# A change to a kernel

A Trainium2 kernel in Tile. Each change is traced through the code before it is run; then its result is given, and at the end why.

## The inputs

From the reference program:

~~~python
D_MODEL = 1024
BATCH = 1
SEQ = 512
DEPTH = 1
EPS = 1e-6
POOL_WINDOWS = (2, 4, 8, 16)
POOL_GROUPS = 4
POOL_WIDTH = D_MODEL // 2
POOL_GROUP_DIM = POOL_WIDTH // POOL_GROUPS
DN_HEADS = 8
DN_HEAD_DIM = 128
DN_WIDTH = DN_HEADS * DN_HEAD_DIM
CONV_WIDTH = 4
CHUNK = 64
PEER_HEADS = 8
N_KEYS = 128
N_EXPERTS = N_KEYS * N_KEYS
PEER_TOPK = 16
PEER_HALF = 128
PEER_QUERY_DIM = 2 * PEER_HALF
PEER_BLOCK = 64
SPLIT_POINTS = (
    POOL_WIDTH,
    POOL_WIDTH + 3 * DN_WIDTH,
    POOL_WIDTH + 4 * DN_WIDTH,
    POOL_WIDTH + 4 * DN_WIDTH + DN_HEADS,
    POOL_WIDTH + 4 * DN_WIDTH + 2 * DN_HEADS,
    POOL_WIDTH + 4 * DN_WIDTH + 2 * DN_HEADS + D_MODEL,
)
IN_COLS = POOL_WIDTH + 4 * DN_WIDTH + 2 * DN_HEADS + 2 * D_MODEL
SSD_HEADS = 16
SSD_HEAD_DIM = 64
SSD_INNER = SSD_HEADS * SSD_HEAD_DIM
SSD_GROUPS = 2
SSD_STATE = 128
SSD_CONV = 4
SSD_SCAN_CHUNK = CHUNK
CONV_DIM = SSD_INNER + 2 * SSD_GROUPS * SSD_STATE
SB_HEADS = 16
SB_HEAD_DIM = 64
SB_BLOCK = 128
def setup_inputs(seed=0):
    out = dict(first_inputs(seed))
    for name, value in second_inputs(seed + 1).items():
        if name != "x":
            out[name + "_2"] = value
    return out
def setup_inputs(seed=0):
    import zlib
    import numpy as np
    out = dict(_drawn_inputs(seed))
    spreads = {}
    factors = {'b_gate_2': 8.0, 'conv_b_2': 3.309}
    for name, (base, spread) in spreads.items():
        noise = np.random.default_rng([zlib.crc32(name.encode()), seed]).standard_normal(out[name].shape)
        drawn = base * np.exp(spread * noise) if base else spread * noise
        out[name] = __import__('jax').numpy.asarray(drawn.astype(out[name].dtype))
    for name, factor in factors.items():
        out[name] = (out[name] * factor).astype(out[name].dtype)
    return out
~~~

## The kernel

This version passes the check below. Parts that the changes do not touch are left out, as marked.

~~~python
from collections import deque
from contextlib import ExitStack
import numpy as np
import concourse.bass as bass
import concourse.tile as tile
from concourse import mybir
F32 = mybir.dt.float32
F32R = mybir.dt.float32r
F16 = mybir.dt.float16
BF = mybir.dt.bfloat16
I32 = mybir.dt.int32
U32 = mybir.dt.uint32
AF = mybir.ActivationFunctionType
OP = mybir.AluOpType
AX = mybir.AxisListType
# ... lines 16 to 21 stand in the diff
H1 = 8
TOPK = 16
WINS = (2, 4, 8, 16)
PAIRS = [(a, min(16, 16 // (a + 1))) for a in range(16)]
NCAND = sum(n for _, n in PAIRS)
V_MIX, V_PS, V_CW, V_DNN, V_FFN, V_NPRE = 0, 8, 12, 108, 109, 117
# ... lines 28 to 42 stand in the diff
        self.n += 1
        return f"{s}_{self.n}"
    def dump(self, name, ap):
        if name in self.a:
            self.nc.sync.dma_start(out=self.a[name], in_=ap)
    def spawn(self, gen, delay=0.0, slack=1.5):
# ... lines 49 to 54 stand in the diff
        except StopIteration:
            self.bg.remove(task)
            return False
        task[1] = max(task[1], self.t - task[2]) + d
        return True
    def pump(self):
        if self.nest:
            return
        self.nest = True
        for task in list(self.bg):
            while task[1] <= self.t and self.step(task):
                pass
# ... lines 67 to 72 stand in the diff
                for o in list(self.bg):
                    if o is not task:
                        while o[1] <= self.t and self.step(o):
# ... lines 76 to 82 stand in the diff
            self.pump()
    def mm(self, ps, l, r, **kw):
        n = 1
        for d in r.shape[1:]:
            n *= d
        self.nc.tensor.matmul(ps, l, r, **kw)
        self.t += max(n, 64) * (4 if r.dtype == F32 else 1) / 2400
    def tr(self, ps, src, ident):
        self.nc.tensor.transpose(ps, src, ident)
        self.t += 0.11
    def rsqrt(self, pool, out, v, tag):
        nc = self.nc
        shp = list(v.shape)
# ... lines 96 to 102 left out
    def split(self, src, hi, lo, scale=None):
        nc = self.nc
        if scale is None:
            nc.scalar.copy(hi, src)
            nc.vector.tensor_tensor(lo, src, hi.bitcast(F32), OP.subtract)
        else:
            nc.scalar.activation(hi, src, AF.Copy if isinstance(scale, float) else AF.Identity, scale=scale)
            nc.vector.scalar_tensor_tensor(out=lo, in0=src, scalar=scale, in1=hi.bitcast(F32),
                                           op0=OP.mult, op1=OP.subtract)
    def fetch(self, i):
# ... lines 113 to 117 left out
        if len(src.shape) == 3:
# ... lines 119 to 121 left out
    def part(self, i):
# ... lines 123 to 129 left out
        eng = self.nc.vector if self.l_dve(i) else self.nc.gpsimd
        eng.tensor_tensor(l, raw, h.bitcast(F32), OP.subtract)
        self.parts[i] = (h, l)
        self.fetched[i] = None
        if self.more or any(raw is r for r in self.raw2):
            self.raws.append(raw)
# ... lines 136 to 140 left out
    def slab(self, name, *idx):
        i = self.cur
        self.cur += 1
        self.rec.append((name, idx))
# ... lines 145 to 158 left out
        if len(src.shape) == 3:
            c = src.shape[1]
            return h.rearrange("p (c w) -> p c w", c=c), l.rearrange("p (c w) -> p c w", c=c)
        return h, l
    def mm3(self, ps, terms, mid=None):
# ... lines 164 to 173 left out
    def proj_feat(self, name, idxs, act, consume, bufs=2, mid=None):
# ... lines 175 to 178 left out
        if self.pending:
# ... lines 180 to 182 left out
            pss = [self.pmm.tile([128, 512], F32, name=self.nm("pf"), tag="mm", bufs=bufs) for _ in first]
# ... lines 184 to 234 left out
    def feat(self, src, dh, dl, scale, pool=None):
        def chunk(c):
            ps = (pool or self.pmm).tile([128, 512], F32, name=self.nm("tp"), tag="tp", bufs=2)
# ... lines 238 to 241 left out
    def sumsq_rs(self, src, rs, div, junk):
        nc = self.nc
        ss = self.sm.tile([128, NT], F32, name=self.nm("ss"), tag="ss4", bufs=2)
# ... lines 245 to 257 left out
    def softplus(self, pool, out, x, tag):
        nc = self.nc
        shp = list(x.shape)
        def T():
            return pool.tile(shp, F32, name=self.nm("sp"), tag=tag + str(T.k), bufs=1)
        T.k = 0
# ... lines 264 to 269 left out
        nc.scalar.activation(e, ab, AF.Exp, scale=-1.0)
# ... lines 271 to 280 left out
    def consts(self):
        nc, a = self.nc, self.a
        self.ctx.enter_context(self.tc.manual_schedule())
        cp = self.ctx.enter_context(self.tc.tile_pool(name="consts", bufs=1))
        self.cp = cp
        self.ident = cp.tile([128, 128], F32, name="ident")
# ... lines 287 to 299 left out
        self.ones = cp.tile([128, 128], F32, name="ones")
# ... lines 301 to 314 left out
        self.big = self.ctx.enter_context(self.tc.tile_pool(name="big", bufs=1))
    def block1(self):
        with self.tc.tile_pool(name="block1sm", bufs=1) as self.sm:
            self.block1_()
    def block1_(self):
        nc, a, tc = self.nc, self.a, self.tc
        vec = self.vec
        with ExitStack() as ctx:
            big = self.big
            self.pmm = ctx.enter_context(tc.tile_pool(name="b1ps", bufs=1, space=PSUM))
# ... lines 325 to 351 left out
            self.drain(self.ba)
# ... lines 353 to 374 left out
            self.drain(bg0)
# ... lines 376 to 385 left out
            self.drain(bg1)
# ... lines 387 to 404 left out
            ss = sm.tile([128, NT, 4], F32, name="ssf")
            def put_h(i):
                def f(t, ps):
                    o = h_out[:, t:t + 2, i * 256:i * 256 + 256]
                    nc.vector.tensor_tensor(o, o, ps, OP.add)
                    junk = self.wk.tile([128, 528], F32, name=self.nm("hj"), tag="sg", bufs=4)[:, :256]
                    for k in range(2):
                        nc.scalar.activation(junk, o[:, k, :], AF.Square, accum_out=ss[:, t + k, i:i + 1])
                    if i < 3 or t == 0:
                        return
                    rs = self.rms(ss)
                    for k in range(NT):
                        if k == 2:
                            nc.scalar.activation(hn[:, k, :], h_out[:, k, :], AF.Copy, scale=rs[:, k:k + 1])
                        else:
                            nc.vector.tensor_scalar(hn[:, k, :], h_out[:, k, :], rs[:, k:k + 1], None, op0=OP.mult)
# ... lines 421 to 427 left out
        ps = self.pmm.tile([128, 512], F32, name=self.nm("pn"), tag="sc", bufs=bufs)
# ... lines 429 to 476 left out
    def conv(self, f, ps, base, nf, out_ap, bias=None):
        nc, vec = self.nc, self.vec
        cw = lambda j: vec[:, base + j * nf + f:base + j * nf + f + 1]
        y = self.wk.tile([128, 512], F32, name=self.nm("cy"), tag="cy", bufs=5)
        nc.scalar.activation(y, ps, AF.Identity, scale=cw(3))
# ... lines 482 to 485 left out
        kw = {} if bias is None else dict(bias=bias)
        nc.scalar.activation(out_ap, y if len(out_ap.shape) == 2 else y.rearrange("p (n t) -> p n t", n=NT),
                             AF.Silu, **kw)
    def pool_in(self, xn):
        nc, a, vec = self.nc, self.a, self.vec
        wk = self.wk
# ... lines 492 to 495 left out
        def pool(gi, xa):
# ... lines 497 to 501 left out
            while d < win:
# ... lines 503 to 509 left out
            p = wk.tile([128, 512], F32, name=self.nm("pl"), tag="cy", bufs=5)
# ... lines 511 to 516 left out
            py = self.pmm.tile([128, 512], F32, name=self.nm("py"), tag="tp", bufs=2)
            self.mm(py, pw[:, gi, :], p, start=True, stop=True)
            self.split(py, yh[:, gi, :], yl[:, gi, :], vec[:, V_PS + gi:V_PS + gi + 1])
        def put_x(gi, ps):
# ... lines 521 to 523 left out
            self.pool_last = self.spawn(pool(gi, xa), 0.5)
        self.proj_feat("w_in_t", range(0, 4), xn, put_x)
    def pool_up(self, xn, merged, blocks):
        nc, wk = self.nc, self.wk
        yh, yl = self.yhl
        for i in blocks:
            sg = wk.tile([128, 528], F32, name=self.nm("sga"), tag="sg", bufs=4)[:, :512]
            def put_g(j, ps, sg=sg):
                nc.scalar.activation(sg, ps, AF.Tanh, scale=0.5)
# ... lines 533 to 536 left out
            if self.pool_last in self.bg:
                self.drain(self.pool_last)
            wpl = self.slab("w_pool_t", i // 2)
            for k, sgk in ((i - 1, sg0), (i, sg)):
                ps = self.pmm.tile([128, 512], F32, name=self.nm("pf"), tag="mm", bufs=2)
# ... lines 542 to 547 left out
    def delta_tiles(self, gi):
        big, sm = self.big, self.sm
        HG = 4
        g = {}
        g["qk"] = big.tile([128, HG, NT, 2, 128], F32, name=self.nm("qk"), tag="F")
        ktvs = big.tile([128, 2, NT, HG, 128], F32, name=self.nm("ktvs"), tag="G")
        g["kt"], g["vs"] = ktvs[:, 0], ktvs[:, 1]
        LTAT = big.tile([128, 2, HG, NT, 128], F32, name=self.nm("LTAT"), tag="H")
        g["LT"], g["AT"] = LTAT[:, 0], LTAT[:, 1]
        return g
    def delta_qk(self, gi, g, xn, after=None):
        nc, wk, sm, dn = self.nc, self.wk, self.sm, self.dn
        h0, HG = 4 * gi, 4
# ... lines 561 to 592 stand in the diff
            self.rsqrt(sm, rr, sse, "rtqk")
            nc.vector.tensor_copy(dn["rq"][:, :, h0:h0 + HG], rr[:, 1])
            nk = sm.tile(sh, F32, name=self.nm("nk"), tag="nk", bufs=2)
# ... lines 596 to 602 left out
    def delta_v(self, gi, g, xn):
        nc, wk = self.nc, self.wk
        h0 = 4 * gi
        vs = g["vs"]
        def late(hh, vt):
            yield 6.0
            pv = self.pmm.tile([128, NT, 128], F32, name=self.nm("pv"), tag="tp", bufs=2)
            for n in range(NT):
                self.tr(pv[:, n, :], vt[:, n * 128:(n + 1) * 128], self.ident)
            nc.vector.tensor_tensor(vs[:, :, hh, :], pv, g["nk"][:, :, hh:hh + 1].to_broadcast([128, NT, 128]),
                                    OP.mult)
            g["v"] += 1
        def putv(hh, ps):
            vt = wk.tile([128, 512], F32, name=self.nm("vt"), tag="cy", bufs=5)
            self.conv(16 + h0 + hh, ps, V_CW, 24, vt)
            self.spawn(late(hh, vt))
        self.proj_feat("w_in_t", range(20 + h0, 24 + h0), xn, putv)
    def delta_bg(self, gi, g, zs):
        nc, wk, sm, dn = self.nc, self.wk, self.sm, self.dn
        h0, HG = 4 * gi, 4
        NU = HG * NT
        sh = [128, NT, HG]
        so = sm.tile(sh, F32, name=self.nm("so"), tag="so", bufs=2)
        qk, kt, vs, LT, AT = (g[k] for k in ("qk", "kt", "vs", "LT", "AT"))
        DTs = []
        for hh in range(HG):
            h = h0 + hh
            pd = self.pmm.tile([128, NT, 128], F32, name=self.nm("pd"), tag="sc", bufs=4)
            DT = wk.tile([128, NT, 128], F32, name=self.nm("DT"), tag="DT", bufs=4)
            self.decay(pd, dn["gr"], H1, h, dn["ng"], DT)
            DTs.append(DT)
# ... lines 634 to 637 left out
        for hh in range(HG):
            DT = DTs[hh]
            for n2 in range(2):
                pp = self.pmm.tile([128, 2, 2, 128], F32, name=self.nm("pp"), tag="sc", bufs=4)
                for i in range(2):
                    n = 2 * n2 + i
                    self.mm(pp[:, i], qk[:, hh, n, 0, :], qk[:, hh, n], start=True, stop=True)
# ... lines 645 to 658 left out
        W = wk.tile([4 * NU, 32, 32], F32, name=self.nm("W"), tag="W")
        yield 4.0
        nc.sync.dma_start(out=W, in_=d1)
# ... lines 662 to 666 left out
        for m in range(31):
# ... lines 668 to 670 left out
            nc.vector.tensor_tensor(tmp, V[:, :nj, m:m + 1].to_broadcast(shp),
                                    W[:, m:m + 1, m + 1:].to_broadcast(shp), OP.mult)
# ... lines 673 to 742 left out
        for n in range(NT):
# ... lines 744 to 746 left out
            if n:
                pk = bank("pks")
# ... lines 749 to 766 left out
            nc.vector.tensor_tensor(w, pt, cc[:, n, :, None].to_broadcast([128, HG, 128]), OP.mult)
            if n < NT - 1:
# ... lines 769 to 772 left out
                for hh in range(HG):
                    self.mm(pS[:, hh, :], kt[:, n, hh, :], wd[:, hh, :], start=True, stop=True)
# ... lines 775 to 791 left out
            jk = wk.tile([128, HG, 128], F32, name=self.nm("jk"), tag="cy", bufs=5)
            nc.vector.tensor_tensor(jk, od, od, OP.mult)
            nc.vector.tensor_reduce(out=so[:, n, :], in_=jk, axis=AX.X, op=OP.add)
# ... lines 795 to 803 left out
        for hh in range(HG):
            nc.vector.tensor_tensor(vs[:, :, hh, :], vs[:, :, hh, :],
                                    ro[:, :, hh:hh + 1].to_broadcast([128, NT, 128]), OP.mult)
        while self.zdone < h0 + HG:
            yield 2.0
        yield 5.0
        for hh in range(HG):
            ps = self.pmm.tile([128, 512], F32, name=self.nm("tpo"), tag="sc", bufs=4)
            for t in range(NT):
                self.tr(ps[:, t * 128:(t + 1) * 128], vs[:, t, hh, :], self.ident)
# ... lines 814 to 816 left out
    def peer(self):
        with self.tc.tile_pool(name="peersm", bufs=1) as self.sm:
            self.peer_()
    def peer_(self):
        nc, a, tc, sm, big = self.nc, self.a, self.tc, self.sm, self.big
        h = self.h
        NE = 128
        ND = S - 128
        with ExitStack() as ctx:
            wk = self.wk = ctx.enter_context(tc.tile_pool(name="pwk", bufs=1))
            dr = ctx.enter_context(tc.tile_pool(name="pdr", bufs=1, space=DRAM))
            Gd = dr.tile([ND // 32, 128, 128, 32], F32, name="Gd")
            Ad = dr.tile([NE // 4, 128, 4, ND], F32, name="Ad")
            pmain = ctx.enter_context(tc.tile_pool(name="pps", bufs=1, space=PSUM))
            self.pmm = pmain
            ctx2 = ExitStack()
            self.ptp = ctx2.enter_context(tc.tile_pool(name="pps1", bufs=1, space=PSUM))
            hn = self.hn
            wf = big.tile([128, D], F32, name="wf", tag="A")
            nc.sync.dma_start(out=wf, in_=a["brow"][:, B_FFN:B_FFN + D].to_broadcast([128, D]))
# ... lines 837 to 840 left out
            nc.sync.dma_start(out=self.iota, in_=a["row"][:, R_IOTA:].to_broadcast([128, 128]))
            hnh = big.tile([128, 8, 512], F32R, name="hnh", tag="F")
            hnl = big.tile([128, 8, 512], F32R, name="hnl", tag="G")
            self.pending = self.feat(hn, hnh, hnl, lambda c: self.vec[:, V_FFN + c:V_FFN + c + 1], self.ptp)
            kt = big.tile([128, 2, H1, 128], F32, name="kt", tag="D")
            keys = [kt[:, i] for i in range(2)]
            nc.sync.dma_start(out=keys[0], in_=a["keys1"])
            nc.sync.dma_start(out=keys[1], in_=a["keys2"])
            vi = hn[:, 1:3, :].rearrange("p a (t r f h k) -> p (a t) r f h k", t=2, r=2, f=2, h=H1)
            self.iota8 = sm.tile([128, 128, 8], F16, name="iota8")
            nc.vector.tensor_copy(self.iota8, self.iota[:, :, None].to_broadcast([128, 128, 8]))
# ... lines 852 to 858 stand in the diff
                    for t in range(NT):
                        self.mm(ps[:, hf, t, :], qs[2 * hh + hf][:, t * 128:(t + 1) * 128], keys[hf][:, hh, :],
                                start=True, stop=True)
                return ps
# ... lines 863 to 872 stand in the diff
                    for t in range(NT):
# ... lines 874 to 885 stand in the diff
                    nc.vector.tensor_tensor(hn[:, 0, :], hn[:, 0, :], wf, OP.mult)
                if j % 2 == 0:
                    k = (j // 2) % 6
# ... lines 889 to 894 stand in the diff
                while sel in self.bg:
                    yield 1.0
                for t in (1, 2, 3):
                    yield from self.route(t)
                    yield from self.gates(t, Gd)
            routing = self.spawn(chain())
# ... lines 901 to 907 left out
            n0 = 0
            def stage(mid=None):
                nonlocal n0
                st = wk.tile([128, 4, ND], F32, name=self.nm("st"), tag="st", bufs=2)
                for k in range(4):
                    nc.scalar.activation(st[:, k, :], down(n0 + k), AF.Gelu)
                    if mid and k == 1:
# ... lines 915 to 922 stand in the diff
            gr = big.tile([128, 2, ND // 32, 4, 32], F32, name="gr", tag="H")
            def load_g(dst, ib):
                nc.sync.dma_start(out=dst, in_=Gd[:, :, 4 * ib:4 * ib + 4, :].rearrange("b j i t -> j b i t"))
            def load_s(ib):
                if 4 * ib < n0:
# ... lines 928 to 939 left out
            def up(i, whl, then=None):
                uh, ul = self.slab("up_t", i)
                wh, wl = whl
                for t in range(3):
                    sl = slice(t * 128, t * 128 + 128)
                    for k, (l, r) in enumerate(((wh, uh), (wh, ul), (wl, uh))):
                        for f in range(2):
                            self.mm(ys[t][:, f, :], l[:, sl], r[:, f * 512:(f + 1) * 512],
                                    start=(self.nup == 0 and k == 0), stop=(self.nup == NE - 1 and k == 2))
# ... lines 949 to 951 left out
                if self.nup == NE - 12:
                    self.more = False
                    self.raws = deque(r for r in self.raws if any(r is b for b in self.raw2))
                if self.nup == NE - 4:
                    assert not any(r is xraw[0] for r in self.fetched.values())
                    self.wf = xraw[0]
                    nc.sync.dma_start(out=self.wf, in_=a["brow"][:, B_FIN:B_FIN + D].to_broadcast([128, D]))
# ... lines 959 to 961 left out
            for ib in range(2):
                if n0 < NE:
# ... lines 964 to 967 left out
            py = ctx.enter_context(tc.tile_pool(name="pps2", bufs=1, space=PSUM))
            ys = [py.tile([128, 2, 512], F32, name=f"y{t}") for t in range(1, NT)]
            gf = {}
            def load_f(ib):
                if n0 <= 4 * ib < NE:
                    gf[ib] = wk.tile([128, ND // 32, 4, 32], F32, name=self.nm("gf"), tag="st", bufs=2)
                    load_g(gf[ib], ib)
            load_f(n0 // 4)
# ... lines 976 to 984 left out
            self.pace = ((NE * 18 * 512 + (NE - n0) * 24 * ND) / 2400 - self.pace2) / (256 - self.ngather)
            pend = [staged()]
            for _ in range(3):
                pend.append(staged())
                up(*pend.pop(0))
            for i in range(n0, NE):
# ... lines 991 to 995 left out
                pend.append((i, weigh(at, gf[i // 4][:, :, i % 4, :])))
                up(*pend.pop(0))
                while si < n0 and si * (NE - n0) < (i - n0 + 1) * n0:
                    pend.append(staged())
                    up(*pend.pop(0))
            while si < n0:
                pend.append(staged())
                if si < n0:
                    up(*pend.pop(0))
            *pend, last = pend
            for p in pend:
                up(*p)
            self.drain(gather[0])
# ... lines 1009 to 1015 left out
            up(*last, add)
# ... lines 1017 to 1029 left out
    def route(self, t, head=None):
        nc, wk = self.nc, self.wk
        W = lambda n, shp, dt=F32, b=1: wk.tile(shp, dt, name=self.nm(n), tag=n, bufs=b)
        hs = slice(0, H1) if head is None else slice(head, head + 1)
        heads, nh = range(hs.start, hs.stop), hs.stop - hs.start
        v, ix = self.rv[:, t, :, hs], self.rix[:, t, :, hs]
        src = W("rsrc", [128, 2, 2, 128]).rearrange("p r f (h k) -> p r f h k", h=H1)[:, :, :, hs]
# ... lines 1037 to 1039 left out
        dst = W("cand", [128, 2, H1, NCAND])[:, :, hs]
        bc = lambda x, n: x.to_broadcast([128, 2, nh, n])
# ... lines 1042 to 1045 left out
            o += nb
        d = dst[..., o:o + 6].rearrange("p r h (a b) -> p r h a b", a=3)
        for b_ in range(2):
            nc.vector.tensor_tensor(d[..., b_], src[:, :, 0, :, 5:8], bc(src[:, :, 1, :, b_:b_ + 1], 3), OP.add)
# ... lines 1050 to 1067 stand in the diff
        for i in range(nh):
            for k in range(16):
                eq = W("eq", [128, NCAND], b=2)
# ... lines 1071 to 1079 stand in the diff
        nc.vector.tensor_tensor(gate, gate, gs[:, :, None].to_broadcast(s8), OP.mult)
# ... lines 1081 to 1087 stand in the diff
        W = lambda n, shp, dt=F32, b=1: wk.tile(shp, dt, name=self.nm(n), tag=n, bufs=b)
        i12 = W("rsrc", [128, 2, 2, 128])[:, 0]
        iu = W("pos", [128, 128], U32)
        nc.vector.tensor_scalar(iu, eid, 7, None, op0=OP.logical_shift_right)
# ... lines 1092 to 1098 stand in the diff
        self.tr(ps[:, 2, :], gate.rearrange("p h k -> p (h k)"), self.ident)
        T = W("T16", [128, 4, 128], F16)
        nc.scalar.copy(T[:, 0:2], ps[:, 0:2])
        nc.scalar.activation(T[:, 2], ps[:, 2], AF.Copy, scale=GS)
        yield 2.0
# ... lines 1104 to 1142 stand in the diff
        h = self.h
        ru = self.big.tile([128, 4, D], F32, name="ringu", tag="A")
        rv = self.big.tile([128, 4, D], F32, name="ringv", tag="B")
        act = wk.tile([128, 128], F32, name=self.nm("act"), tag="act")
        wgt = wk.tile([128, 128], F32, name=self.nm("wgt"), tag="wgt")
        items = []
        for hh in range(H1 + 1):
            for k in range(16):
                if hh < H1:
                    items.append((0, 16 * hh + k))
                if hh:
                    items.append((1, 16 * (hh - 1) + k))
        done, nf, self.ngather = [0, 0], 0, 0
        def fetch():
            nonlocal nf
            while (nf < len(items) and items[nf][1] < done[items[nf][0]] + 4
# ... lines 1159 to 1166 left out
        for n, (kind, s) in enumerate(items):
            while nf <= n:
                yield 0.5
                fetch()
            if kind == 0:
                nc.vector.scalar_tensor_tensor(out=hn[:, 3, :], in0=ru[:, s % 4, :], scalar=1.0, in1=hn[:, 0, :],
                                               op0=OP.mult, op1=OP.mult, accum_out=act[:, s:s + 1])
                if s % 16 == 15:
                    sl = slice(s - 15, s + 1)
                    nc.scalar.activation(wgt[:, sl], act[:, sl], AF.Gelu)
                    nc.vector.tensor_tensor(wgt[:, sl], wgt[:, sl], gate[:, s // 16, :], OP.mult)
# ... lines 1178 to 1180 left out
            yield self.pace
            done[kind] = s + 1
            self.ngather += 1
            fetch()
    def widen(self, gw, g, nh):
        nc = self.nc
        nc.vector.memset(gw, 0.0)
        for k in (0, 32):
            nc.vector.tensor_copy(gw[:, :, k:k + nh], g)
    def decay_rows(self, gr, gw, nh, bufs):
        nc = self.nc
        ps = self.pmm.tile([128, 512], F32, name=self.nm("pgr"), tag="sc", bufs=bufs)
        for n in range(NT):
            self.mm(ps[0:32 + nh, n * 128:n * 128 + 128], gw[:, n, :], self.triu, start=True, stop=True)
        nc.scalar.copy(gr[0:32 + nh], ps[0:32 + nh])
        nc.vector.tensor_tensor(gr[32:32 + nh], ps[32:32 + nh], gr[32:32 + nh].bitcast(F32), OP.subtract)
    def decay(self, pd, gr, nh, col, nb, out):
        nc = self.nc
        self.mm(pd, self.identb, self.mnegb[:, None, :].to_broadcast([128, NT, 128]),
                start=True, stop=False, skip_group_check=True)
        self.mm(pd, self.pick[0:32 + nh, col:col + 1].to_broadcast([32 + nh, 128]),
                gr[0:32 + nh].rearrange("p (n i) -> p n i", n=NT), start=False, stop=True, skip_group_check=True)
        for n in range(NT):
            nc.scalar.activation(out[:, n, :], pd[:, n, :], AF.Exp, bias=nb[:, n, col:col + 1])
    def block2(self):
        with self.tc.tile_pool(name="block2sm", bufs=1) as self.sm:
            self.block2_()
    def block2_(self):
# ... lines 1209 to 1212 left out
        with ExitStack() as ctx:
            wk = self.wk = ctx.enter_context(tc.tile_pool(name="swk", bufs=1))
            self.pmm = ctx.enter_context(tc.tile_pool(name="sps", bufs=1, space=PSUM))
# ... lines 1216 to 1222 left out
            late = None
            def turn(src, dst, copy):
                yield 4.5
                pt = self.pmm.tile([128, NT, 128], F32, name=self.nm("ptb"), tag="tp", bufs=2)
                for n in range(NT):
                    self.tr(pt[:, n, :], src[:, n * 128:(n + 1) * 128], self.ident)
# ... lines 1229 to 1237 left out
            def put_xs(f, ps):
# ... lines 1239 to 1241 left out
                late = self.spawn(turn(y, xt[:, :, f * 128:(f + 1) * 128], nc.vector.tensor_copy))
# ... lines 1243 to 1257 left out
            self.drain(norm)
# ... lines 1259 to 1266 left out
        with ExitStack() as ctx:
            wk = self.wk = ctx.enter_context(tc.tile_pool(name="bwk", bufs=1))
            self.pmm = ctx.enter_context(tc.tile_pool(name="bps", bufs=1, space=PSUM))
# ... lines 1270 to 1280 left out
            def qk_slab(f, which, mid):
                def put(j, ps):
                    scale = (0.125, 1.0)[which]
                    T = lambda n, b=1: wk.tile([128, 512], F32R, name=self.nm(n), tag=f"{n}{which}", bufs=b)
# ... lines 1285 to 1349 left out
        with ExitStack() as ctx:
            wk = self.wk = ctx.enter_context(tc.tile_pool(name="cwk", bufs=1))
            self.pmm = ctx.enter_context(tc.tile_pool(name="cps", bufs=1, space=PSUM))
# ... lines 1353 to 1356 left out
            ss = sm.tile([128, NT, 4], F32, name="ss3")
            x2 = self.x2
            def put_o(i):
                def f(t, ps):
                    sl = slice(i * 256, i * 256 + 256)
                    for k in range(2):
                        nc.scalar.activation(junk, ps[:, k, :], AF.Square, accum_out=ss[:, t + k, i:i + 1])
                    nc.vector.tensor_tensor(out[:, t:t + 2, sl], ps,
                                            wpost[:, None, sl].to_broadcast([128, 2, 256]), OP.mult)
                    if i < 3 or t == 0:
                        return
                    rs = self.rms(ss)
                    for k in range(NT):
                        if k == 3:
                            nc.scalar.activation(out[:, k, :], out[:, k, :], AF.Copy, scale=rs[:, k:k + 1])
                            nc.gpsimd.tensor_tensor(out[:, k, :], out[:, k, :], x2[:, k, :], OP.add)
                        else:
                            nc.vector.scalar_tensor_tensor(out=out[:, k, :], in0=out[:, k, :], scalar=rs[:, k:k + 1],
                                                           in1=x2[:, k, :], op0=OP.mult, op1=OP.add)
                        nc.sync.dma_start(out=a["out"][k * 128:(k + 1) * 128, :], in_=out[:, k, :])
# ... lines 1377 to 1384 left out
    def norms2(self, xnh, xnl, xs):
        nc, sm, h = self.nc, self.sm, self.h
        hw, ss = self.hw, self.ss2
        T = lambda n: sm.tile([128, NT], F32, name=n)
# ... lines 1389 to 1399 left out
        def finish():
            yield 12.0
            self.rsqrt(sm, r1, v1, "rt4")
            for t in range(NT):
                nc.vector.tensor_scalar(h[:, t, :], hw[:, t, :], r1[:, t:t + 1], None, op0=OP.mult)
                yield 2.0
# ... lines 1406 to 1408 left out
    def scan_rates(self, xn):
        nc, a, sm, wk = self.nc, self.a, self.sm, self.wk
# ... lines 1411 to 1413 left out
        T = lambda n, dt=F32: sm.tile(sh, dt, name=n)
# ... lines 1415 to 1443 left out
    def scan(self, xt, yt, late):
        while late in self.bg:
            yield 1.0
        nc, wk, r, bc, bt = self.nc, self.wk, self.sr, self.bc, self.bt
# ... lines 1448 to 1507 left out
        ready = None
        weights(0)
        yield 2.0
        for h in range(16):
# ... lines 1512 to 1515 left out
            ready = h, within(h)
            yield 3.0
        apply(*ready)
    def scan_norm(self, task, yt, zt, yf, B8):
        nc, sm = self.nc, self.sm
        while task in self.bg:
            yield 1.0
        s8 = sm.tile([128, NT, 2], F32, name="s8g")
        for t in range(NT):
            nc.vector.tensor_tensor(yt[:, t, :], yt[:, t, :], zt[:, t, :], OP.mult)
            for g in range(2):
                nc.scalar.activation(zt[:, t, g * 512:(g + 1) * 512], yt[:, t, g * 512:(g + 1) * 512], AF.Square,
                                     accum_out=s8[:, t, g:g + 1])
# ... lines 1529 to 1542 left out
    def gate2(self, xn, slab, col, mid=None, fn=AF.Tanh):
        sg = self.wk.tile([128, 512], F32, name=self.nm("sg2"), tag="sg", bufs=4)
        self.proj_feat("w_in2_t", [slab], xn, lambda j, ps: self.nc.scalar.activation(
            sg, ps, fn, scale=0.5, bias=self.hbg[:, col:col + 1]), mid=mid)
        return sg
    def stick(self, s_, vt, og, oh, ol):
        nc, wk = self.nc, self.wk
# ... lines 1550 to 1552 left out
        W = lambda n, dt=F32: wk.tile([128, 1280], dt, name=self.nm(n), tag=n, bufs=1)
        for f in range(8):
# ... lines 1555 to 1572 left out
            hi, lo = W("sbh", F32R), W("sbl", F32R)
# ... lines 1574 to 1681 left out
    for name, shape in outs.items():
# ... lines 1683 to 1696 left out
~~~

## The check

Each version is built for the chip and then run in the instruction-level simulator with its race detector on. The run must end, and the outputs must be finite and agree with the reference within bounds. A version can fail by a data race, a semaphore race, a deadlock, NaN or inf, wrong values, a read of memory that it has not written, or a refusal by the build. The simulator fills memory that was never written with NaN and refuses most reads of bytes that still belong to an earlier tile. Tile gives a tile its slot at its first write; tiles of one tag take their slots in the order in which the code first writes them, while other ready work may be reordered; a deadlock over slots is found when the kernel is built.

## Change 1, to the kernel above

~~~diff
--- before.py
+++ after.py
@@ -16,6 +16,7 @@
 PSUM = bass.MemoryType.PSUM
 DRAM = bass.MemoryType.DRAM
 EPS = 1e-6
+DEBUG = 0
 GS = 2.0 ** 15
 S, D = 512, 1024
 NT = 4
@@ -28,15 +29,40 @@
 V_CW2, V_CB2, V_BG2, V_SSDN, V_N = 125, 173, 185, 201, 209
 R_AL, R_DTB, R_AL2, R_DTB2, R_DSK, R_INV, R_IOTA, R_N = 0, 8, 16, 32, 48, 64, 128, 256
 B_FFN, B_FIN, B_POST = 0, 1024, 2048
+class Engine:
+    def __init__(self, k, i, eng, per_elem):
+        self.k, self.i, self.eng, self.per_elem = k, i, eng, per_elem
+    def __getattr__(self, name):
+        f = getattr(self.eng, name)
+        if name == "dma_start" or not callable(f):
+            return f
+        def call(*args, **kw):
+            n = 0
+            for ap in (*args, *kw.values()):
+                if hasattr(ap, "shape"):
+                    n = max(n, int(np.prod(ap.shape[1:])) / (2 if ap.dtype == F16 else 1))
+            done = self.k.done
+            fixed = 0.07 + 0.065 * ("accum_out" in kw) + 0.06 * (n < 64)
+            done[self.i] = max(done[self.i], self.k.t) + fixed + n * self.per_elem
+            return f(*args, **kw)
+        return call
+class Core:
+    def __init__(self, k, nc):
+        self.nc = nc
+        self.vector, self.scalar = Engine(k, 0, nc.vector, 0.00106), Engine(k, 1, nc.scalar, 0.0009)
+    def __getattr__(self, name):
+        return getattr(self.nc, name)
 class K:
     def __init__(self, tc, ctx, a, plan=None):
-        self.tc, self.nc, self.ctx, self.a = tc, tc.nc, ctx, a
+        self.tc, self.ctx, self.a = tc, ctx, a
+        self.done, self.forced = [0.0, 0.0], False
+        self.nc = Core(self, tc.nc)
         self.n = 0
         self.plan, self.rec = plan, []
         self.fetched, self.parts, self.cur = {}, {}, 0
         self.t, self.bg, self.nest = 0.0, [], False
         self.pending = None
-        self.pace, self.pace2, self.gpace = 4.5, 1.0, 5.0
+        self.pace, self.pace2, self.gpace = 4.5, 1.0, 4.0
         self.rpace, self.space, self.routed = 3.4, 2.2, 0
         self.l_dve = lambda i: False
     def nm(self, s):
@@ -49,6 +75,13 @@
         task = [gen, self.t + delay, slack]
         self.bg.append(task)
         return task
+    def when(self, t):
+        while self.t < t and not self.forced:
+            yield t - self.t
+    def dve(self, lat=0.2):
+        return self.when(self.done[0] + lat)
+    def act(self, lat=0.2):
+        return self.when(self.done[1] + lat)
     def step(self, task):
         try:
             d = next(task[0])
@@ -67,6 +100,7 @@
         self.nest = False
     def drain(self, task):
         nested, self.nest = self.nest, True
+        forced, self.forced = self.forced, self.forced or nested
         while task in self.bg:
             if task[1] > self.t and not nested:
                 self.t = task[1]
@@ -76,7 +110,7 @@
                             pass
             if task in self.bg:
                 self.step(task)
-        self.nest = nested
+        self.nest, self.forced = nested, forced
     def until(self, cond):
         while not cond():
             self.t = max(self.t, min(o[1] for o in self.bg))
@@ -561,32 +595,27 @@
         qk, kt = g["qk"], g["kt"]
         sh = [128, NT, HG]
         ss = sm.tile([128, 2, NT, HG], F32, name=self.nm("ssqk"), tag="ssqk", bufs=2)
-        sqs = {}
-        def finish(hh):
-            pss = self.pmm.tile([128, 2, NT], F32, name=self.nm("pss"), tag="tp", bufs=2)
-            for j in range(2):
-                for n in range(NT):
-                    self.mm(pss[:, j, n:n + 1], sqs[hh, j][:, n, :], self.ones[:, 0:1], start=True, stop=True)
-            nc.vector.tensor_copy(ss[:, :, :, hh], pss)
+        def late(hh, j):
+            yield from self.act(0.3)
             pk = self.pmm.tile([128, NT, 128], F32, name=self.nm("pk"), tag="tp", bufs=2)
             for n in range(NT):
-                self.tr(pk[:, n, :], qk[:, hh, n, 0, :], self.ident)
-            nc.vector.tensor_copy(kt[:, :, hh, :], pk)
-        def late(hh):
-            yield 5.5
-            finish(hh)
-        task = None
+                self.tr(pk[:, n, :], qk[:, hh, n, j, :], self.ident)
+            jk = wk.tile([128, NT, 128], F32, name=self.nm("sq"), tag="cy", bufs=5)
+            for n in range(NT):
+                nc.scalar.activation(jk[:, n, :], pk[:, n, :], AF.Square, accum_out=ss[:, j, n, hh:hh + 1])
+            if j == 0:
+                nc.vector.tensor_copy(kt[:, :, hh, :], pk)
+        tasks = []
         for hh in range(HG):
             def put(j, ps, hh=hh):
                 self.conv((8 if j == 0 else 0) + h0 + hh, ps, V_CW, 24, qk[:, hh, :, j, :])
-                sqs[hh, j] = wk.tile([128, NT, 128], F32, name=self.nm("sq"), tag="cy", bufs=5)
-                nc.scalar.activation(sqs[hh, j], qk[:, hh, :, j, :], AF.Square)
+                tasks.append(self.spawn(late(hh, j)))
             self.proj_feat("w_in_t", [4 + 2 * (h0 + hh), 5 + 2 * (h0 + hh)], xn, put)
             if after and hh == 0:
                 after()
-            task = self.spawn(late(hh))
         def norms():
-            self.drain(task)
+            for task in tasks:
+                self.drain(task)
             sse = sm.tile([128, 2, NT, HG], F32, name=self.nm("sse"), tag="sse", bufs=2)
             nc.vector.tensor_scalar(sse, ss, EPS, None, op0=OP.add)
             rr = sm.tile([128, 2, NT, HG], F32, name=self.nm("rr"), tag="rr", bufs=2)
@@ -852,7 +881,7 @@
             self.rv = vi[:, :, 0]
             self.rix = vi[:, :, 1].bitcast(U32)
             qh = big.tile([128, 4, 2, 512], F32, name="qh", tag="H")
-            qs, gather = [], []
+            qs, made, gather = [], [], []
             def scores(hh):
                 ps = self.ptp.tile([128, 2, NT, 128], F32, name=self.nm("psc"), tag="gb", bufs=2)
                 for hf in range(2):
@@ -863,10 +892,10 @@
             def selects():
                 ready = deque()
                 for hh in range(H1):
-                    while len(qs) < 2 * hh + 2:
+                    while len(made) < 2 * hh + 2:
                         yield 0.5
                     if not ready:
-                        yield 1.5
+                        yield from self.when(made[2 * hh + 1])
                         ready.append(scores(hh))
                         yield 1.5
                     sc = ready.popleft()
@@ -874,12 +903,12 @@
                         self.top16(*((sc[:, hf, t, :],
                                       wk.tile([128, 128], F32, name=self.nm("sc2"), tag="sc2", bufs=2),
                                       self.rv[:, t, hf, hh, :], self.rix[:, t, hf, hh, :]) for hf in range(2)))
-                        yield self.space
+                        yield from self.dve(-1.0)
                         if t == 0:
                             yield from self.route(0, hh)
                             if hh == 0:
                                 gather.append(self.spawn(self.gather(hn), slack=30.0))
-                        if t == 2 and len(qs) >= 2 * hh + 4:
+                        if t == 2 and len(made) >= 2 * hh + 4 and made[2 * hh + 3] <= self.t:
                             ready.append(scores(hh + 1))
             def put_q(j, ps):
                 if j == 0:
@@ -889,6 +918,7 @@
                     pair = qh[:, k] if k < 4 else wk.tile([128, 2, 512], F32, name=self.nm("q"), tag="o12", bufs=2)
                     qs.extend((pair[:, 0], pair[:, 1]))
                 nc.scalar.copy(qs[j], ps)
+                made.append(self.done[1] + 0.2)
             sel = self.spawn(selects())
             self.proj_feat("w_q_t", range(16), (hnh, hnl), put_q)
             def chain():
@@ -915,8 +945,10 @@
                         mid()
                 nc.sync.dma_start(out=Ad[n0 // 4], in_=st)
                 n0 += 4
-            while routing in self.bg:
+            while routing in self.bg and n0 <= NE - 4:
                 stage()
+            self.drain(routing)
+            if DEBUG: print("n0", n0, self.t, self.done, self.ngather)
             self.l_dve = lambda i: i % 4 == 0
             self.raws.extend(hn[:, 1 + i, :] for i in range(2))
             ar = big.tile([128, 2, 4, ND], F32, name="ar", tag="D")
@@ -1050,18 +1082,19 @@
         o += 6
         nc.vector.tensor_tensor(dst[..., o:o + 8], src[:, :, 0, :, 8:16], bc(src[:, :, 1, :, 0:1], 8), OP.add)
         cand, cidx = dst[:, 0], dst[:, 1]
-        yield 2.0 if nh > 1 else 0.5
+        yield from self.dve(-1.0)
         tv = W("tv", [128, H1, 16])[:, hs]
         pos = W("pos", [128, H1, 16], U32)[:, hs]
         ct = W("ct", [128, 2, NCAND])
         for i in range(0, nh, 2):
             self.top16(*((cand[:, j, :], ct[:, j % 2, :], tv[:, j, :], pos[:, j, :]) for j in range(i, min(i + 2, nh))))
-            yield self.space if nh > 1 else 0.7
+            yield from self.dve(-1.0)
         if t or not head:
             self.eidg = [W(f"eid{t == 0}", [128, 128], U32), W(f"gate{t == 0}", [128, H1, 16])]
         eid, gate = self.eidg[0], self.eidg[1][:, hs]
         s8 = [128, nh, 16]
         nc.vector.tensor_tensor(gate, tv, tv[:, :, 0:1].to_broadcast(s8), OP.subtract)
+        ready = self.done[0] + 0.3
         pf = W("pf", [128, H1, 16])[:, hs]
         nc.vector.tensor_copy(pf, pos)
         ef = W("ef", [128, H1, 16])[:, hs]
@@ -1071,9 +1104,10 @@
                 nc.vector.scalar_tensor_tensor(out=eq, in0=self.iota[:, 0:NCAND], scalar=pf[:, i, k:k + 1],
                                                in1=cidx[:, i, :], op0=OP.is_equal, op1=OP.mult,
                                                accum_out=ef[:, i, k:k + 1])
-            if i == 0:
-                nc.scalar.activation(gate, gate, AF.Exp)
-            yield self.rpace
+                if i == 0 and k == 11:
+                    yield from self.when(ready)
+                    nc.scalar.activation(gate, gate, AF.Exp)
+            yield from self.dve(-1.0)
         gs = W("gs", [128, H1])[:, hs]
         nc.vector.tensor_reduce(out=gs, in_=gate, axis=AX.X, op=OP.add)
         nc.vector.reciprocal(gs, gs)
@@ -1081,7 +1115,7 @@
         nc.vector.tensor_copy(eid[:, 16 * hs.start:16 * hs.stop], ef.rearrange("p h k -> p (h k)"))
         if t == 0:
             self.eid0, self.routed = self.eidg, head + 1
-        yield 2.0 if nh > 1 else 0.5
+        yield from self.dve(-1.0)
     def gates(self, t, Gd):
         nc, wk = self.nc, self.wk
         eid, gate = self.eidg
@@ -1092,7 +1126,7 @@
         nc.vector.tensor_copy(i12[:, 0], iu)
         nc.vector.tensor_scalar(iu, eid, 127, None, op0=OP.bitwise_and)
         nc.vector.tensor_copy(i12[:, 1], iu)
-        yield 1.5
+        yield from self.dve()
         ps = self.ptp.tile([128, 4, 128], F32, name=self.nm("pt3"), tag="tp", bufs=2)
         self.tr(ps[:, 0, :], i12[:, 0], self.ident)
         self.tr(ps[:, 1, :], i12[:, 1], self.ident)
@@ -1104,39 +1138,30 @@
         nc.vector.scalar_tensor_tensor(out=T[:, 3], in0=ps[:, 2], scalar=GS, in1=T[:, 2],
                                        op0=OP.mult, op1=OP.subtract)
         def finish(b, s, stg, o0, o1):
-            for q4 in range(2):
-                ps = self.ptp.tile([128, 4, 2, 128], F32, name=self.nm("pg4"), tag="gb", bufs=2)
-                for q in range(4):
-                    x = 4 * q4 + q
-                    self.mm(ps[:, q], o0[:, :, x], o1[:, :, :, x], start=True, stop=True)
-                c = 8 * s + 4 * q4
-                hi = W("oh3", [128, 512], b=2).rearrange("p (q i) -> p q i", q=4)
-                nc.scalar.activation(hi, ps[:, :, 0], AF.Copy, scale=1 / GS)
-                nc.vector.scalar_tensor_tensor(out=stg[:, :, c:c + 4].rearrange("p i t -> p t i"), in0=ps[:, :, 1],
-                                               scalar=1 / GS, in1=hi, op0=OP.mult, op1=OP.add)
+            ps = self.ptp.tile([128, 8, 128], F32, name=self.nm("pg8"), tag="gb", bufs=2)
+            for q in range(8):
+                for k in range(2):
+                    self.mm(ps[:, q], o0[:, :, q], o1[:, k, :, q], start=(k == 0), stop=(k == 1))
+            nc.scalar.activation(stg[:, :, 8 * s:8 * s + 8].rearrange("p i t -> p t i"), ps, AF.Copy, scale=1 / GS)
             if s == 3:
                 for i in range(0, 128, 32):
                     nc.sync.dma_start(out=Gd[4 * (t - 1) + b][:, i:i + 32], in_=stg[:, i:i + 32])
-        last = None
         shp = [128, 128, 8]
         for b in range(4):
             stg = self.big.tile([128, 128, 32], F32, name=self.nm("stg"), tag="DH"[b % 2])
             for s in range(4):
-                x = 32 * b + 8 * s
+                x, begin = 32 * b + 8 * s, self.t
                 col = lambda k: T[:, k, None, x:x + 8].to_broadcast(shp)
                 oi = W("eq", [128, 512], F32, 2).bitcast(F16).rearrange("p (i t) -> p i t", t=8)
                 o0 = W("oh0", [128, 512], F32, 2).bitcast(F16).rearrange("p (i t) -> p i t", t=8)
                 o1 = W("o12", [128, 2, 512], F32, 2).bitcast(F16).rearrange("p k (i t) -> p k i t", t=8)
                 nc.vector.tensor_tensor(oi, self.iota8, col(0), OP.is_equal)
-                nc.vector.tensor_tensor(o1[:, 0], oi, col(2), OP.mult)
-                nc.vector.tensor_tensor(o1[:, 1], oi, col(3), OP.mult)
-                yield self.gpace / 2
-                if last:
-                    finish(*last)
+                nc.vector.tensor_tensor(o1, oi[:, None].to_broadcast([128, 2, 128, 8]),
+                                        T[:, 2:4, None, x:x + 8].to_broadcast([128, 2, 128, 8]), OP.mult)
                 nc.vector.tensor_tensor(o0, self.iota8, col(1), OP.is_equal)
-                last = (b, s, stg, o0, o1)
-                yield self.gpace / 2
-        finish(*last)
+                yield from self.dve()
+                finish(b, s, stg, o0, o1)
+                yield from self.when(begin + self.gpace)
     def gather(self, hn):
         nc, a, wk = self.nc, self.a, self.wk
         eid, gate = self.eid0
~~~

### Trace

1. The hunks in order.
- a. `DEBUG = 0`, a constant.
- b. `Engine` and `Core` wrap `nc.vector` and `nc.scalar` and keep a time model in `self.done`; `gpace` goes from 5.0 to 4.0.
- c. `when`, `dve`, `act`: generators that delay emission; `drain` sets `forced`.
- d. `delta_qk`: `late(hh, j)` transposes both q and k into `pk` (PSUM, tag "tp"), squares into `jk` (tag "cy") with `accum_out` into `ss`; `sqs` and `pss` go; `norms` drains `tasks`.
- e. `selects`: waits on `made` in place of `len(qs)`.
- f. The `stage()` loop gains `n0 <= NE - 4` and `self.drain(routing)`.
- g. `route`: yields change; the Exp on `gate` moves inside the k loop.
- h. `gates.finish`: one `[128, 8, 128]` "gb" tile, two accumulating matmuls per q, one ScalarE copy to `stg`; "oh3" goes; `o1` is written by one `tensor_tensor`; `finish` runs in the same trip.

2. Wrappers. `call` returns `f(*args, **kw)` unchanged, and other engines pass through `Core.__getattr__`. `self.tc.nc` is untouched. The methods `dve` and `act` are distinct from the attribute `l_dve`, and the local `act` in `gather` is not on `self`. No instruction changes here.

3. Can `when` spin for ever? It exits when `self.t >= t` or `forced`. In a nested drain `self.t` does not move, but `forced` is true, so `when` yields nothing. In a plain drain, `self.t = task[1]` advances. The loop `while task[1] <= self.t` in `pump` receives d = t − self.t > 0, and `task[1] = max(task[1], self.t - slack) + d` grows on each step until it passes `self.t`. The `gather` task with slack 30 uses plain yields. All these loops end.

4. Can `drain` meet a finished task? `while task in self.bg` is false at once. The test compares lists whose first element is a distinct generator, so there is no false match. `norms` therefore emits all eight `late` tasks before `tensor_scalar(sse, ss, EPS...)` reads `ss`.

5. Values in `delta_qk`. `qk[:, hh, n, j, :]` has features on partitions and tokens along the free axis. After `self.tr`, `pk[:, n, :]` has tokens on partitions, and Square with `accum_out=ss[:, j, n, hh:hh + 1]` sums 128 features per token. The removed matmul against `ones[:, 0:1]` gave the same sum at `ss[:, j, n, hh]`. With j in 0..1, n in 0..3 and hh in 0..3, all 32 columns get one writer each. The task is spawned after `self.conv` has emitted the Silu into that slice of `qk`, so the write precedes the read in program order.

6. Bank conflict on `pk`? It is 512 fp32, one bank. For j = 0 ScalarE reads it four times and VectorE copies it. The Trainium skill, PSUM — Partial Sum Buffer, says two engines reading one bank and quadrant together collide. Both readers use one Tile tile, and Tile serializes same-bank pairs of two engines within a tensor; the printed `self.split(py, ...)` depends on that same ordering. A slot's next writer waits for the release after all readers.

7. Is a read moved ahead of its writer? `kt` for hh < 3 is written by tasks that `norms` drains, which is stronger than before, when only the last task was drained. `delta_bg` reads `kt` later; the lines that order it after `norms` are left out.

8. Slot cycles on "cy" (5) and "tp" (2). In `late`, `pk` is written, `jk` is written, and every reader of both is emitted with no yield between. Each `jk` has no reader and frees after its four writes. The long-lived `sqs` tiles, up to two or more held over 5.5 time units, are gone, so "cy" pressure falls. `jk` is 2048 bytes per partition, the size of `y`.

9. `selects`. Before, `qs.extend` added two entries at even j, so `len(qs)` could run one ahead of the copy. Now `made.append` follows `nc.scalar.copy(qs[j], ps)`. For hh = 0, `len(made) >= 2` means `qs[0]` and `qs[1]` are written; for hh = 7, 16 entries are needed and `made[15]` exists. The prefetch needs `len(made) >= 2*hh + 4`, which for hh = 7 is 18 and never holds. This read is safer than before.

10. Can a q buffer be rewritten before `scores` reads it? `k = (j // 2) % 6` reuses `qh[:, 0]` at j = 12 and `qh[:, 1]` at j = 14, so `scores(0)` and `scores(1)` must be emitted earlier. One q slab is presumably 24 matmuls of 512 columns, about 5 units; the loop is left out. Head 0 scores near slab 2. The yields are now `dve(-1.0)`, tied to the VectorE backlog. One head costs four `top16` calls and one `route(0, hh)` of about 30 small operations, some tens of units at most, while j = 14 lies about 70 units in. `scores(1)` comes at t == 2 of head 0 or right after it. Heads 4 and 5 take the two "o12" slots, and their readers are emitted before `chain` starts `gates`.

11. `route`. `gate` is written by the subtract, then Exp runs once at i == 0, k == 11, which is reached for nh = 1 and nh = 8. `tensor_reduce(out=gs, in_=gate...)` follows both loops. The new yield lets `gather` interleave, but it reads `gate[:, s // 16, :]` only for routed heads, and `self.routed` is set after the final multiply. The condition in `fetch` is partly left out.

12. `finish` accumulation. The tile is 8 × 128 × 4 = 4096 bytes, two banks, as are `psc` and the old `pg4`. q = 0..3 lie in bank 0 and q = 4..7 in bank 1. For q = 0: `start=True` clears the bank's bits and writes columns 0–127, then k = 1 adds. For q = 1: the start clears bits but not data, so columns 0–127 keep their finished sum. q = 7 closes bank 1 the same way. The Trainium skill, TensorE: Matmul & The Clock Gate, states that matmuls start and end in program order, and the kernel runs under `manual_schedule`. No two groups are open together. The result is (hi + lo)/GS in fp32, as before. The target `stg[:, :, 8s:8s+8]` as "p t i" is [128, 8, 128], matching `ps`; s = 0..3 cover 32 columns before the DMA at s == 3. The ScalarE read spans two banks, 1024 elements, which trn2 allows.

13. The merged `o1` write. Output is [128, 2, 128, 8] F16, three free dims. `oi[:, None]` is [128, 1, 128, 8] and `T[:, 2:4, None, x:x + 8]` is [128, 2, 1, 8]; both broadcast to the output shape, from SBUF at partition 0. Row k takes `T[:, 2 + k]`, the old `col(2)` and `col(3)`. The rhs `o1[:, k, :, q]` is [128, 128] with step 8.

14. Stage count. n0 takes 0, 4, …; the guard stops at 128, and `Ad[n0 // 4]` reaches index 31 of 32. `if n0 < NE` and `load_f` guard n0 = 128, and the divisor `256 - self.ngather` stays positive while gather is paced at 4.5 units. The new n0 cannot be computed from the printed lines.

15. No traced access fails. The riskiest is the ScalarE and VectorE read of `pk` in one bank, closed by Tile's same-bank serialization; next is the reuse of `qh`, closed by the margin in step 10. The remaining risk lies in timing-dependent emission through lines left out. The forecast is a pass.

Verdict before the run: it passes the check (chance of passing: 75 in 100).

### Result

The version passed the check.

## Why change 1 passed

A near version read memory that it had not written, or went out of bounds:

~~~text
RuntimeError: Attempt to read data for sbuf tensor qh_4309 (id: 384) accessed memory that's potentially conflicting with
  - mh_3513 (line 359, 
~~~

From that version to this one (the hunks that bear on the fault; 7 others are left out):

~~~diff
--- before.py
+++ after.py
@@ -885,5 +882,5 @@
             self.rix = vi[:, :, 1].bitcast(U32)
             qh = big.tile([128, 4, 2, 512], F32, name="qh", tag="H")
-            qs, gather = [], []
+            qs, made, gather = [], [], []
             def scores(hh):
                 ps = self.ptp.tile([128, 2, NT, 128], F32, name=self.nm("psc"), tag="gb", bufs=2)
@@ -896,8 +893,8 @@
                 ready = deque()
                 for hh in range(H1):
-                    while len(qs) < 2 * hh + 2:
+                    while len(made) < 2 * hh + 2:
                         yield 0.5
                     if not ready:
-                        yield 1.5
+                        yield from self.when(made[2 * hh + 1])
                         ready.append(scores(hh))
                         yield 1.5
@@ -912,5 +909,5 @@
                             if hh == 0:
                                 gather.append(self.spawn(self.gather(hn), slack=30.0))
-                        if t == 2 and len(qs) >= 2 * hh + 4:
+                        if t == 2 and len(made) >= 2 * hh + 4 and made[2 * hh + 3] <= self.t:
                             ready.append(scores(hh + 1))
             def put_q(j, ps):
@@ -922,4 +919,5 @@
                     qs.extend((pair[:, 0], pair[:, 1]))
                 nc.scalar.copy(qs[j], ps)
+                made.append(self.done[1] + 0.2)
             sel = self.spawn(selects())
             self.proj_feat("w_q_t", range(16), (hnh, hnl), put_q)
~~~

The weak place is `scores`, which reads `qs[2 * hh + hf]` from the background task `selects`. In `put_q`, `qs.extend((pair[:, 0], pair[:, 1]))` adds two entries at even j, but `nc.scalar.copy(qs[j], ps)` fills one. After j = 2, `len(qs)` is 4 while `qs[3]`, that is `qh[:, 1, 1]`, is unwritten.

The near version gated on `len(qs) < 2 * hh + 2` and `len(qs) >= 2 * hh + 4`, so a score matmul could be traced before the odd copy, and Tile orders a read only behind writes traced earlier. The message fits: a read of `qh_4309` met bytes of `mh_3513`, an earlier tile whose allocation is left out. It names no head; one of heads 0 to 3, the first users of `qh`, is likely.

This version holds because `made.append(...)` follows the copy and both gates count `len(made)`. The order comes from the code; the refusal of an earlier tile's bytes comes from the message.

The kernel before the change has the same `len(qs)` gates. Only emission timing protected them there, likely through its fixed yields and the left-out `proj_feat` loop. On a chip such a read would give stale scores (not run).

The trace in hindsight. Step 9 decided it: it saw `len(qs)` running one ahead of the copy and closed the read with `made.append`.

Step 3 is false in "In a nested drain `self.t` does not move": `tr` adds 0.11 and `mm` adds its column time whenever the drained task emits them. The exit through `forced` still holds.

Step 6 is false in saying that `self.split(py, ...)` depends on the same-bank ordering: its VectorE instruction reads `hi`, which the ScalarE instruction writes, so a data dependency already orders the two reads of `py`.

Step 15 ranked `pk` and the reuse of `qh` as riskiest; the near run points to the first read of `qh`.

Steps 7, 10, 11 and 14 rested on left-out lines, and the 70-unit margin of step 10 on a guessed 24 matmuls per slab. The pass shows that the reuse at j = 12 and 14 and the new `n0`, whose value is not printed, do no harm for this emission order, in the simulator only.

To carry over. When a change retimes the yields of background generators, check that each gate before a read counts writes already emitted, not buffers handed out. A list extended by two entries before one copy lets the reader be traced ahead of the second write.
